# A change to a kernel

A Trainium2 kernel in Tile for eight cores. Each change is traced through the code before it is run; then its result is given, and at the end why.

## The inputs

From the reference program:

~~~python
D_MODEL = 1024
BATCH = 1
SEQ = 2048
DEPTH = 1
CTX_LEN = 256
GRID_W = 64
MIX_WIDTH = D_MODEL
CONV_WIDTH = MIX_WIDTH // 2
RG_WIDTH = MIX_WIDTH - CONV_WIDTH
CONV_K = 31
CONV_PAD = (CONV_K - 1) // 2
RG_CONV_K = 4
RG_PAD_L = RG_CONV_K // 2
RG_PAD_R = RG_CONV_K - 1 - RG_PAD_L
RG_HEADS = 8
RG_HEAD_DIM = RG_WIDTH // RG_HEADS
RG_C = 8.0
FFN_DIM = ((11 * D_MODEL // 4 + 127) // 128) * 128
FFN_CONV_K = 3
N_MOD = 6
LN_EPS = 1e-5
DEEPNORM_ALPHA = (2.0 * DEPTH) ** 0.25
DEEPNORM_BETA = (8.0 * DEPTH) ** -0.25
COL_CONV_GATE = CONV_WIDTH
COL_RG_X = 2 * CONV_WIDTH
COL_RG_GATE = 2 * CONV_WIDTH + RG_WIDTH
IN_COLS = 2 * CONV_WIDTH + 2 * RG_WIDTH
kernel_name = "hybrid_conformer_rglru_dit_trunk"
~~~

The reference program's inputs, by name, type and shape, before any split over the cores:

~~~text
x: bfloat16 [1, 2048, 1024]
c: bfloat16 [1, 1024]
ctx: bfloat16 [1, 256, 1024]
c_ctx: bfloat16 [1024]
w_ada: bfloat16 [1, 1024, 6144]
b_ada: bfloat16 [1, 6144]
w_in: bfloat16 [1, 1024, 2048]
conv_w: bfloat16 [1, 31, 512]
conv_b: bfloat16 [1, 512]
conv_ln_g: bfloat16 [1, 512]
conv_ln_b: bfloat16 [1, 512]
rg_conv_w: bfloat16 [1, 4, 512]
rg_conv_b: bfloat16 [1, 512]
rg_wa: bfloat16 [1, 2, 8, 64, 64]
rg_ba: bfloat16 [1, 2, 512]
rg_wx: bfloat16 [1, 2, 8, 64, 64]
rg_bx: bfloat16 [1, 2, 512]
rg_lambda: bfloat16 [1, 2, 512]
w_out: bfloat16 [1, 1024, 1024]
ln1_g: bfloat16 [1, 1024]
ln1_b: bfloat16 [1, 1024]
ffn_up: bfloat16 [1, 1024, 5632]
ffn_dw: bfloat16 [1, 3, 3, 5632]
ffn_dw_b: bfloat16 [1, 5632]
ffn_down: bfloat16 [1, 2816, 1024]
ln2_g: bfloat16 [1, 1024]
ln2_b: bfloat16 [1, 1024]
~~~

## The kernel

This version passes the check below. Parts that the changes do not touch are left out, as marked.

~~~python
from concourse import bass, mybir
from concourse.masks import make_identity
BF = mybir.dt.bfloat16
F32 = mybir.dt.float32
A = mybir.ActivationFunctionType
O = mybir.AluOpType
E = mybir.EngineType
G = [list(range(8))]
ALPHA = 2.0 ** 0.25
EPS = 1e-5
DBG = None
def input_shard_spec():
    s8 = ("core_a", "core_b", "hbm")
    return {
        "x": (None, s8, None),
        "ctx": (None, s8, None),
        "conv_w": (None, None, s8),
        "conv_b": (None, s8),
        "rg_conv_w": (None, None, s8),
        "rg_conv_b": (None, s8),
        "rg_wa": (None, None, s8, None, None),
        "rg_ba": (None, None, s8),
# ... lines 23 to 26 left out
def kernel(tc, ins, outs):
    nc = tc.nc
    with tc.manual_schedule(engines={E.PE, E.Activation, E.DVE, E.Pool}):
        body(tc, nc, ins, outs[0])
def body(tc, nc, ins, out):
    def dbg(name, ap):
        if DBG is None:
            return
        d = nc.dram_tensor(name, list(ap.shape), ap.dtype)
        nc.sync.dma_start(out=d[tuple(slice(None) for _ in ap.shape)], in_=ap)
        DBG.append(name)
    def xchg(dst, items):
        with tc.collective(replica_groups=G, shared_outs=[dst], sems=1) as cc:
            (r,) = cc.sems
            tot = 0
            for o, i, form, pat, sizes in items:
                tot += cc.remote_dma_broadcast_einops(o, i, remote_sem=r, sizes=sizes, **{form: pat})
            cc.wait_inc(r, tot, acquire=[dst])
    def a2a(dst, o, i):
        xchg(dst, [(o, i, "rearrange", "R p S c -> S p R c", None)])
    def gather(dst, o, i):
        xchg(dst, [(o, i, "repeat", "R p f -> S p R f", None)])
# ... lines 49 to 53 left out
    ):
        def bank(i, dt=F32, shape=None):
            return pp.tile(shape or [128, 512], dt, name=f"pb{i}", tag=f"pb{i}")
        def hold(ap):
            nc.vector.memset(ap, 0.0)
        ident = cp.tile([128, 128], BF, name="ident")
        make_identity(nc, ident[:])
        eps = cp.tile([128, 1], F32, name="eps")
        nc.vector.memset(eps[:], EPS)
        ones_bd = cp.tile([128, 128], BF, name="ones_bd")
# ... lines 64 to 66 left out
        id64 = cp.tile([128, 64], BF, name="id64")
        nc.vector.tensor_tensor(id64[:], ident[:, 0:64], ident[:, 64:128], O.add)
        id32 = cp.tile([128, 32], BF, name="id32")
        nc.vector.tensor_tensor(id32[:], id64[:, 0:32], id64[:, 32:64], O.add)
        WU = cp.tile([128, 8, 704], BF, name="WU")
        DW = cp.tile([128, 6, 9, 32], BF, name="DW")
        DWB = cp.tile([128, 4, 6], F32, name="DWB")
        P3c = cp.tile([128, 32], F32, name="P3c")
        A2 = cp.tile([128, 8, 4], F32, name="A2")
        A2f = A2[:].rearrange("p r b -> p (r b)")
        LT = cp.tile([128, 2, 1024], BF, name="LT")
        LTd = cp.tile([128, 2, 512], BF, name="LTd")
        h2s = cp.tile([128, 2, 8, 128], BF, name="h2s")
        xr1 = cp.tile([128, 2, 1024], BF, name="xr1")
        A2b = cp.tile([128, 32], BF, name="A2b")
        junk = cp.tile([128, 1], F32, name="junk")
        def warm(func):
            nc.scalar.activation(junk[:], eps[:], func)
        with tc.sbuf_pool(name="mix", bufs=1) as mp:
            cin = mp.tile([128, 2, 8], BF, name="cin")
# ... lines 87 to 89 left out
            wadaA = mp.tile([128, 8, 256], BF, name="wadaA")
            nc.sync.dma_start(out=wadaA[:], in_=wada_src[:, :, bass.ds(pid * 256, 256)])
            PbA = mp.tile([2, 128], BF, name="PbA")
# ... lines 93 to 95 left out
            x_sb = mp.tile([128, 2, 1024], BF, name="x_sb", tag="x_sb")
# ... lines 97 to 101 left out
            ctx_sb = mp.tile([32, 1024], BF, name="ctx_sb")
            nc.scalar.dma_start(out=ctx_sb[:], in_=ins["ctx"][0])
            warm(A.Silu)
            win = [mp.tile([128, 8, 512], BF, name=f"win{i}", tag=f"win{i}") for i in range(4)]
            win_src = ins["w_in"][0].rearrange("(k p) n -> p k n", p=128)
            def load_win(i, n):
                c0 = 256 * n
                nc.sync.dma_start(
                    out=win[i][:, :, c0 : c0 + 256], in_=win_src[:, :, 512 * i + c0 : 512 * i + c0 + 256]
                )
            load_win(2, 0)
            P1 = mp.tile([40, 128], BF, name="P1")
# ... lines 114 to 116 left out
            nc.gpsimd.dma_start(out=P1d[37:38], in_=ins["rg_ba"][:])
            nc.gpsimd.dma_start(out=P1d[38:39], in_=ins["rg_bx"][:])
            nc.gpsimd.dma_start(out=P1d[39:40], in_=ins["rg_lambda"][:])
            nc.gpsimd.dma_start(out=P1d[35:36], in_=ins["conv_b"][:].unsqueeze(1).to_broadcast([1, 2, 64]))
            nc.gpsimd.dma_start(out=P1d[0:31], in_=ins["conv_w"][0].unsqueeze(1).to_broadcast([31, 2, 64]))
            XL = mp.tile([128, 2056], BF, name="XL")
            XC = mp.tile([128, 264], BF, name="XC")
            nc.gpsimd.memset(XL[:, 0:2], 0.0)
            nc.gpsimd.memset(XL[:, 2048:2056], 0.0)
            nc.gpsimd.memset(XC[:, 0:2], 0.0)
            nc.gpsimd.memset(XC[:, 256:264], 0.0)
            U = mp.tile([128, 8, 158], BF, name="U")
            nc.gpsimd.memset(U[0:64, 0, 0:15], 0.0)
            nc.gpsimd.memset(U[64:128, 7, 143:158], 0.0)
            WA = mp.tile([128, 2, 128], BF, name="WA")
            nc.vector.memset(WA[:], 0.0)
            WAc = mp.tile([128, 2, 64], BF, name="WAc")
            wadaB = mp.tile([128, 8, 512], BF, name="wadaB")
            P3 = mp.tile([36, 128], BF, name="P3")
            P2 = mp.tile([9, 2, 352], BF, name="P2")
            PB = mp.tile([6, 128], BF, name="PB")
            nc.gpsimd.memset(PB[:], 0.0)
            def load_wadaB():
                hold(wadaB[:, 0, 0:512:256])
                for n in range(2):
                    c0 = 256 * n
                    nc.sync.dma_start(
                        out=wadaB[:, :, c0 : c0 + 256], in_=wada_src[:, :, bass.ds(2048 + c0 + pid * 512, 256)]
                    )
                nc.sync.dma_start(
                    out=P3[32:36, :],
                    in_=ins["b_ada"][:, bass.ds(2048 + pid * 512, 512)].rearrange("o (m n) -> (o m) n", m=4),
                )
            def load_params():
                hold(P3[0:8, 0:2])
                for i, nm in enumerate(["ln1_g", "ln1_b"]):
                    nc.sync.dma_start(out=P3[8 * i : 8 * i + 8, :], in_=ins[nm][0, :].rearrange("(k p) -> k p", p=128))
                for i, nm in enumerate(["conv_ln_g", "conv_ln_b"]):
                    nc.sync.dma_start(
                        out=P3[16 + 8 * i : 24 + 8 * i, :].rearrange("r (q c) -> r q c", q=2),
                        in_=ins[nm][0, :].rearrange("(r c) -> r c", c=64).unsqueeze(1).to_broadcast([8, 2, 64]),
                    )
                nc.sync.dma_start(
                    out=P2[:],
                    in_=ins["ffn_dw"][0].rearrange("a b (g c) -> (a b) g c", g=2)[:, :, bass.ds(pid * 352, 352)],
                )
                for g in range(2):
                    b_src = ins["ffn_dw_b"]
                    nc.sync.dma_start(
                        out=PB[3 * g : 3 * g + 2, :],
                        in_=b_src[0, bass.ds(2816 * g + pid * 352, 256)].rearrange("(i c) -> i c", c=128),
                    )
                    nc.sync.dma_start(
                        out=PB[3 * g + 2 : 3 * g + 3, 0:96], in_=b_src[:, bass.ds(2816 * g + 256 + pid * 352, 96)]
                    )
            wo_src = ins["w_out"][0].rearrange("(r p) d -> p r d", p=64)
            WO = {}
            def load_wo(i, t):
                WO[i] = mp.tile([128, 4, 1024], BF, name=f"WO{i}", tag=t)
                hold(WO[i][:, 0, 0:2])
                for q in range(2):
                    nc.sync.dma_start(out=WO[i][64 * q : 64 * q + 64], in_=wo_src[:, 4 * i : 4 * i + 4, :])
            up_src = ins["ffn_up"][0].rearrange("(k p) (g n) -> p k g n", p=128, g=2)
            def load_late():
                hold(WU[:, 0, 0:704:64])
                for g in range(2):
                    for c0, n, d0 in ((0, 256, 256 * g), (256, 64, 512 + 64 * g), (320, 32, 640 + 32 * g)):
                        nc.sync.dma_start(out=WU[:, :, d0 : d0 + n], in_=up_src[:, :, g, bass.ds(pid * 352 + c0, n)])
                hold(LT[:, :, 0])
                for i, nm in enumerate(["ln1_g", "ln1_b"]):
                    nc.sync.dma_start(out=LT[:, i, :], in_=ins[nm][:, :].to_broadcast([128, 1024]))
            cc16 = mp.tile([128, 2, 8], BF, name="cc16")
# ... lines 189 to 191 left out
            bA = mp.tile([128, 2], F32, name="bA")
# ... lines 193 to 203 left out
            a1 = mp.tile([128, 4], F32, name="a1")
            for m in range(2):
                nc.vector.tensor_scalar(a1[:, 2 * m : 2 * m + 2], a1p[:, 2 * m : 2 * m + 2], bA[:, m : m + 1], None, O.add)
            A1 = mp.tile([128, 8, 4], F32, name="A1")
# ... lines 208 to 219 left out
            xT = mp.tile([128, 8, 2, 128], BF, name="xT")
            ctxT = mp.tile([128, 8, 32], BF, name="ctxT")
# ... lines 222 to 231 left out
            hT = mp.tile([128, 8, 2, 144], BF, name="hT")
            nc.vector.tensor_scalar(A1f[:, 8:16, :], A1f[:, 8:16, :], 1.0, None, O.add)
            for k in range(8):
                o, i = hT[:, k, :, 0:128], xT[:, k]
                if k % 3 == 2:
                    nc.scalar.activation(o, i, A.Identity, scale=A1f[:, 8 + k, 0:1], bias=A1f[:, k, 0:1])
                else:
                    nc.vector.tensor_scalar(o, i, A1f[:, 8 + k, 0:1], A1f[:, k, 0:1], O.mult, O.add)
            ctm = mp.tile([128, 8, 32], BF, name="ctm")
            nc.gpsimd.tensor_tensor(ctm[:], ctxT[:], A1f[:, 8:16, 1:2].to_broadcast([128, 8, 32]), O.mult)
            for h in range(2):
                nc.gpsimd.tensor_tensor(
                    hT[:, :, h, 128:144],
                    ctm[:, :, 16 * h : 16 * h + 16],
                    A1f[:, 0:8, 1:2].to_broadcast([128, 8, 16]),
                    O.add,
                )
            for n in range(5):
                mm(bank(6 + n % 2)[:], lhsT=ident[:], rhs=x_sb[:, 0, 0:512], start=True, stop=True)
            rx = mp.tile([128, 8, 144], BF, name="rx")
            for g, (s0, n) in enumerate(((0, 3), (3, 3), (6, 2))):
                ps = bank(g)
                pv = ps[:, 0:432].rearrange("p (s c) -> p s c", s=3)
                for s in range(n):
                    w0 = 64 * (s0 + s)
                    for k in range(8):
                        for h in range(2):
                            mm(
                                pv[64 * h : 64 * h + 64, s, :],
                                lhsT=win[2][:, k, w0 : w0 + 64],
                                rhs=hT[:, k, h, :],
                                start=k == 0,
                                stop=k == 7,
                            )
                nc.scalar.copy(rx[:, s0 : s0 + n, :], pv[:, 0:n, :])
            pat = "R (h p) S c -> S p R h c"
            with tc.collective(replica_groups=G, shared_outs=[XL[:], XC[:]], sems=1) as cc:
# ... lines 269 to 282 left out
            P1c = mp.tile([128, 40], F32, name="P1c")
            nc.vector.tensor_copy(P1c[:], pt1[:, 0:40])
            CW = mp.tile([128, 2, 64], BF, name="CW")
# ... lines 286 to 290 left out
            sp = mp.tile([128, 4], F32, name="sp")
# ... lines 292 to 295 left out
            hb2 = mp.tile([128, 2], F32, name="hb2")
            nc.vector.tensor_scalar(hb2[:], P1c[:, 37:39], 0.5, None, O.mult)
            for d in range(2):
                sl = slice(64 * d, 64 * d + 64)
                nc.vector.tensor_copy(WA[sl, :, sl], WAc[sl])
            ax = mp.tile([128, 2, 1024], BF, name="ax")
            nc.vector.tensor_scalar(ax[:], x_sb[:], ALPHA, None, O.mult)
            CD = mp.tile([128, 31, 64], BF, name="CD")
            nc.vector.scalar_tensor_tensor(
                CD[:],
                id64[:].unsqueeze(1).to_broadcast([128, 31, 64]),
                0.5,
                P1c[:, 0:31].unsqueeze(2).to_broadcast([128, 31, 64]),
                O.mult,
                O.mult,
            )
            us = mp.tile([128, 8, 128], BF, name="us")
            tg = mp.tile([128, 8, 128], BF, name="tg")
            def proj_h(w, half, b):
                ps = bank(b).rearrange("p (s c) -> p s c", s=4)
                for s in range(4):
                    w0 = 64 * (4 * half + s)
                    for k in range(8):
                        for h in range(2):
                            mm(
                                ps[64 * h : 64 * h + 64, s, :],
                                lhsT=win[w][:, k, w0 : w0 + 64],
                                rhs=hT[:, k, h, 0:128],
                                start=k == 0,
                                stop=k == 7,
                            )
                return ps
            def cg(half):
                ps = proj_h(1, half, 3 + half)
                nc.scalar.activation(tg[:, 4 * half : 4 * half + 4, :], ps, A.Tanh, scale=0.5)
            def cv(half):
                ps = proj_h(0, half, 5 + half)
                sl = slice(4 * half, 4 * half + 4)
                nc.vector.scalar_tensor_tensor(us[:, sl, :], tg[:, sl, :], 1.0, ps, O.add, O.mult)
            pgate = {}
            def gate_mm(half):
                pg = bank(5 + half).rearrange("p (s c) -> p s c", s=4)
                for s in range(4):
                    w0 = 64 * (4 * half + s)
                    for k in range(8):
                        for q in range(2):
                            mm(
                                pg[64 * q : 64 * q + 64, s, :],
                                lhsT=win[3][:, k, w0 : w0 + 64],
                                rhs=hT[:, k, :, 64 * q : 64 * q + 64],
                                start=k == 0,
                                stop=k == 7,
                            )
                pgate[half] = pg
            L = 2304
            xr = mp.tile([128, L], BF, name="xr")
            ta = mp.tile([128, L], F32, name="ta")
            av = mp.tile([128, L], F32, name="av")
            u1 = mp.tile([128, L], BF, name="u1")
            hs = mp.tile([128, L], BF, name="hs")
            chunks = [(0, 256)] + [(256 + 512 * c, 512) for c in range(4)]
            A2s, TI = {}, {}
            def rg_conv(c):
                c0, n = chunks[c]
                src, t0, T = (XC, 0, 256) if c0 == 0 else (XL, c0 - 256, 2048)
                pc = bank((0, 1, 0, 1, 0)[c])
                for p in range(2):
                    f = src[:, t0 + 2 * p : t0 + 2 * p + n]
                    e = T - t0 + 2 * p
                    b = src[:, e - n : e][:, ::-1]
                    mm(pc[0:64, 0:n], lhsT=CW[:, p, :], rhs=f, start=p == 0, stop=p == 1)
                    mm(pc[64:128, 0:n], lhsT=CW[:, p, :], rhs=b, start=p == 0, stop=p == 1)
                sl = slice(c0, c0 + n)
                nc.vector.tensor_scalar(xr[:, sl], pc[:, 0:n], P1c[:, 36:37], None, O.add)
            def rg_gates(c):
                c0, n = chunks[c]
                sl = slice(c0, c0 + n)
                pa = bank((2, 3, 2, 0, 2)[c])
                px = bank((7, 4, 7, 1, 7)[c])
                mm(pa[:, 0:n], lhsT=WA[:, 0, :], rhs=xr[:, sl], start=True, stop=True)
                mm(px[:, 0:n], lhsT=WA[:, 1, :], rhs=xr[:, sl], start=True, stop=True)
                nc.scalar.activation(ta[:, sl], pa[:, 0:n], A.Tanh, scale=0.5, bias=hb2[:, 0:1])
                ti = TI[c] = mp.tile([128, 512], BF, name="ti", bufs=3)
                nc.scalar.activation(ti[:, 0:n], px[:, 0:n], A.Tanh, scale=0.5, bias=hb2[:, 1:2])
                nc.scalar.activation(av[:, sl], ta[:, sl], A.Exp, scale=sp[:, 1:2], bias=sp[:, 1:2])
                a2 = A2s[c] = mp.tile([128, 512], F32, name="a2", bufs=2)
                nc.gpsimd.tensor_tensor(a2[:, 0:n], av[:, sl], av[:, sl], O.mult)
                nc.scalar.activation(ta[:, sl], ta[:, sl], A.Tanh, scale=sp[:, 2:3], bias=sp[:, 2:3])
            def rg_u(c):
                c0, n = chunks[c]
                sl = slice(c0, c0 + n)
                nc.vector.scalar_tensor_tensor(u1[:, sl], TI[c][:, 0:n], 1.0, xr[:, sl], O.add, O.mult)
                nc.vector.scalar_tensor_tensor(ta[:, sl], A2s[c][:, 0:n], 1.0, ta[:, sl], O.add, O.mult)
            def rg_scan(c):
                c0, n = chunks[c]
                sl = slice(c0, c0 + n)
                sq = mp.tile([128, 512], BF, name="sq", bufs=5)
                nc.scalar.activation(sq[:, 0:n], ta[:, sl], A.Sqrt, scale=0.25)
                nc.vector.tensor_tensor(u1[:, sl], u1[:, sl], sq[:, 0:n], O.mult)
                init = 0.0 if c0 == 0 else hs[:, c0 - 1 : c0]
                nc.vector.tensor_tensor_scan(hs[:, sl], av[:, sl], u1[:, sl], init, O.mult, O.add)
            cps = []
            def conv_taps(k0, k1):
                if not cps:
                    cps.extend([bank(3), bank(4)])
                for k in range(k0, k1):
                    for h in range(2):
                        for q in range(2):
                            mm(
                                cps[h][64 * q : 64 * q + 64, :],
                                lhsT=CD[64 * h : 64 * h + 64, k, :],
                                rhs=U[64 * h : 64 * h + 64, :, 64 * q + k : 64 * q + k + 64],
                                start=k == 0,
                                stop=k == 30,
                            )
            pd = {}
            def ada2():
                pb = pd["A"] = bank(5, BF, [128, 1024])
                nc.tensor.transpose(pb[:, 0:36], P3[:], ident[0:36, 0:36])
                a2p = bank(6)
                for m in range(4):
                    for j in range(8):
                        mm(
                            a2p[:, m : m + 1],
                            lhsT=wadaB[:, j, 128 * m : 128 * m + 128],
                            rhs=cc16[:, 0:1, j],
                            start=j == 0,
                            stop=j == 7,
                        )
                nc.vector.tensor_copy(P3c[:], pb[:, 0:32])
                P3b = mp.tile([128, 4], F32, name="P3b")
                nc.vector.tensor_copy(P3b[:], pb[:, 32:36])
                a2c = mp.tile([128, 4], F32, name="a2c")
                nc.vector.tensor_tensor(a2c[:], a2p[:, 0:4], P3b[:], O.add)
                gather(A2[:], A2[:], a2c[:])
            G1r = mp.tile([128, 1024], BF, name="G1r")
            G2r = cp.tile([128, 1024], BF, name="G2r")
            def bcast_row(o, c0, b):
                for e in range(2):
                    pg = bank(b)
                    for k in range(4):
                        c = c0 + 4 * e + k
                        mm(
                            pg[:, 128 * k : 128 * k + 128],
                            lhsT=A2b[:, c : c + 1].to_broadcast([128, 128]),
                            rhs=ident[:],
                            start=True,
                            stop=True,
                        )
                    nc.scalar.copy(o[:, 512 * e : 512 * e + 512], pg[:])
            def fold(e, i, j):
                e.tensor_tensor(WO[i][:, j], WO[i][:, j], G1r[:], O.mult)
            DWc = cp.tile([128, 6, 10], F32, name="DWc")
            DWn = mp.tile([128, 6], F32, name="DWn")
            def dw_params():
                P2x = mp.tile([9, 2, 128], BF, name="P2x")
                nc.vector.tensor_copy(P2x[:, 0, :].rearrange("p (g c) -> p g c", g=2), P2[:, :, 256:320])
                for o in range(2):
                    nc.vector.tensor_copy(
                        P2x[:, 1, 64 * o : 64 * o + 64].rearrange("p (g c) -> p g c", g=2), P2[:, :, 320:352]
                    )
                pb = bank(7, BF, [128, 1024])
                blocks = [P2[:, 0, 0:128], P2[:, 0, 128:256], P2[:, 1, 0:128], P2[:, 1, 128:256], P2x[:, 0, :], P2x[:, 1, :]]
                for b in range(6):
                    nc.tensor.transpose(pb[:, 10 * b : 10 * b + 9], blocks[b], ident[0:9, 0:9])
                nc.tensor.transpose(pb[:, 64:70], PB[:], ident[0:6, 0:6])
                nc.vector.tensor_copy(DWc[:, :, 0:9], pb[:, 0:60].rearrange("p (b r) -> p b r", r=10)[:, :, 0:9])
                nc.vector.tensor_copy(DWn[:], pb[:, 64:70])
            cg(0)
            cg(1)
            rg_conv(0)
            load_wadaB()
            for n in range(2):
                hold(win[3][:, 0, 256 * n : 256 * n + 2])
                load_win(3, n)
            load_params()
            rg_conv(1)
            cv(0)
            rg_gates(0)
            cv(1)
            a2a(U[:], U[:, :, 15:143], us[:])
            rg_gates(1)
            rg_conv(2)
            rg_u(0)
            rg_conv(3)
            ada2()
            rg_gates(2)
            rg_u(1)
            rg_conv(4)
            gate_mm(0)
            rg_u(2)
            nc.vector.tensor_copy(U[64:128, :, 0:15], U[0:64, :, 128:143])
            nc.vector.tensor_copy(U[0:64, :, 143:158], U[64:128, :, 15:30])
            nc.vector.tensor_copy(U[0:64, 1:8, 0:15], U[64:128, 0:7, 128:143])
            nc.vector.tensor_copy(U[64:128, 0:7, 143:158], U[0:64, 1:8, 15:30])
            load_wo(2, "win2")
            load_wo(3, "win1")
            load_wo(0, "win0")
            rg_gates(3)
            nc.vector.tensor_copy(A2b[:], A2f)
            conv_taps(0, 4)
            rg_gates(4)
            bcast_row(G1r[:], 0, 6)
            conv_taps(4, 12)
            gate_mm(1)
            load_wo(1, "win3")
            conv_taps(12, 20)
            dw_params()
            conv_taps(20, 31)
            rg_u(3)
            for j in range(4):
                fold(nc.vector, 2, j)
            rg_u(4)
            for j in range(2):
                fold(nc.gpsimd, 3, j)
            warm(A.Sqrt)
            for c in range(5):
                rg_scan(c)
            yv = mp.tile([128, 8, 2, 64], BF, name="yv")
            nc.scalar.activation(
                yv[:, :, 0, :], cps[0][:].rearrange("p (s t) -> p s t", s=8), A.Identity, bias=P1c[:, 35:36]
            )
            nc.vector.tensor_scalar(
                yv[:, :, 1, :], cps[1][:].rearrange("p (s t) -> p s t", s=8), P1c[:, 35:36], None, O.add
            )
            YC = mp.tile([128, 8, 128], BF, name="YC")
            a2a(YC[:], YC[:], yv[:].rearrange("p s h t -> p s (h t)"))
            warm(A.Gelu_apprx_tanh)
            gate = mp.tile([128, 8, 128], BF, name="gate")
            for half in range(2):
                sl = slice(4 * half, 4 * half + 4)
                nc.scalar.activation(gate[:, sl, :], pgate[half], A.Gelu_apprx_tanh)
            ysq = mp.tile([128, 8, 128], BF, name="ysq")
            hsum = mp.tile([128, 8, 128], BF, name="hsum")
            fw = hs[:, 256:L].rearrange("p (b sh q t) -> p b sh q t", b=2, sh=8, q=2)
            bw = hs[:, 256:L][:, ::-1].rearrange("p (b sh q t) -> p b sh q t", b=2, sh=8, q=2)
            for b in range(2):
                ph = bank(b)
                for q in range(2):
                    mm(ph[64 * q : 64 * q + 64, :], lhsT=ident[:, 0:64], rhs=fw[:, b, :, q, :], start=True, stop=False)
                for q in range(2):
                    mm(ph[64 * q : 64 * q + 64, :], lhsT=ident[:, 64:128], rhs=bw[:, b, :, q, :], start=False, stop=True)
                nc.scalar.copy(hsum[:, 4 * b : 4 * b + 4, :], ph[:].rearrange("p (s c) -> p s c", s=4))
            YH = mp.tile([128, 8, 128], BF, name="YH")
            a2a(YH[:], YH[:], hsum[:])
            warm(A.Sqrt)
            for j in range(2, 4):
                fold(nc.vector, 3, j)
            for j in range(4):
                fold(nc.vector, 0, j)
            for j in range(4):
                fold(nc.gpsimd, 1, j)
            nc.vector.tensor_tensor(ysq[:], YC[:], YC[:], O.mult)
            st = bank(2)
            for r in range(8):
                mm(st[:, 0:128], lhsT=ones_bd[:], rhs=YC[:, r, :], start=r == 0, stop=r == 7)
            st2 = bank(7)
            for r in range(8):
                mm(st2[:, 0:128], lhsT=ones_bd[:], rhs=ysq[:, r, :], start=r == 0, stop=r == 7)
            m2 = mp.tile([128, 128], F32, name="m2")
            nc.scalar.activation(m2[:], st[:, 0:128], A.Square)
            var = mp.tile([128, 128], F32, name="var")
            nc.vector.scalar_tensor_tensor(var[:], m2[:], -1.0, st2[:, 0:128], O.mult, O.add)
            nc.scalar.activation(var[:], var[:], A.Sqrt, bias=eps[:])
            warm(A.Silu)
            rsb = mp.tile([128, 128], BF, name="rsb")
            with nc.allow_low_precision(reason="the factor multiplies a bf16 operand"):
                nc.vector.reciprocal(rsb[:], var[:])
            nm = mp.tile([128, 128], BF, name="nm")
            nc.vector.scalar_tensor_tensor(nm[:], st[:, 0:128], -1.0, rsb[:], O.mult, O.mult)
            yn = mp.tile([128, 8, 128], BF, name="yn")
            ycv = mp.tile([128, 8, 128], BF, name="ycv")
            for r0 in range(0, 8, 2):
                sl = slice(r0, r0 + 2)
                nc.vector.tensor_tensor(yn[:, sl], YC[:, sl], rsb[:].unsqueeze(1).to_broadcast([128, 2, 128]), O.mult)
                nc.vector.tensor_tensor(yn[:, sl], yn[:, sl], nm[:].unsqueeze(1).to_broadcast([128, 2, 128]), O.add)
            for r in range(8):
                nc.scalar.activation(
                    ycv[:, r, :], yn[:, r, :], A.Silu, scale=P3c[:, 16 + r : 17 + r], bias=P3c[:, 24 + r : 25 + r]
                )
            warm(A.Sqrt)
            yrg = mp.tile([128, 8, 128], BF, name="yrg")
            for half in range(2):
                sl = slice(4 * half, 4 * half + 4)
                nc.vector.tensor_tensor(yrg[:, sl], YH[:, sl], gate[:, sl], O.mult)
            dbg("ycv", ycv[:])
            dbg("yrg", yrg[:])
            t1p = [[bank(0), bank(1)], [bank(3), bank(4)]]
            for q in range(2):
                for dh in range(2):
                    mm(
                        t1p[q][dh][:],
                        lhsT=ident[:],
                        rhs=ax[:, q, 512 * dh : 512 * dh + 512],
                        start=True,
# ... lines 591 to 593 left out
            def w_out(r, last=False):
                y = yrg if r >= 8 else ycv
                for dh in range(2):
                    for q in range(2):
                        mm(
                            t1p[q][dh][:],
                            lhsT=y[64 * q : 64 * q + 64, r % 8, :],
                            rhs=WO[r // 4][64 * q : 64 * q + 64, r % 4, 512 * dh : 512 * dh + 512],
                            start=False,
                            stop=last,
                            skip_group_check=True,
                        )
            for r in range(8, 16):
                w_out(r)
            hg = cp.tile([128, 8], F32, name="hg")
            hb = cp.tile([128, 8], F32, name="hb")
            nc.vector.scalar_tensor_tensor(hg[:], A2f[:, 16:24], 1.0, P3c[:, 0:8], O.add, O.mult)
            nc.vector.scalar_tensor_tensor(hb[:], A2f[:, 16:24], 1.0, P3c[:, 8:16], O.add, O.mult)
            nc.vector.tensor_tensor(hb[:], hb[:], A2f[:, 8:16], O.add)
            load_late()
            for sg in range(4):
                for i in range(4):
                    p = 32 * ((i + sg) % 4)
                    nc.gpsimd.tensor_copy(DWB[p : p + 32, sg, :], DWn[32 * i : 32 * i + 32, :])
            for r in range(8):
                w_out(r, r == 7)
            bst = cp.tile([128, 2, 2, 6], F32, name="bst")
            mv = cp.tile([128, 2, 2], F32, name="mv")
            sd = cp.tile([128, 2, 3], F32, name="sd")
            xh = cp.tile([128, 2, 1024], BF, name="xh")
            def stats(q):
                for dh in range(2):
                    nc.vector.bn_stats(bst[:, q, dh, :], t1p[q][dh][:])
                nc.vector.bn_aggr(mv[:, q, :], bst[:, q])
                nc.scalar.activation(sd[:, q, 0:1], mv[:, q, 1:2], A.Sqrt, bias=eps[:])
            def inv(q):
                nc.vector.reciprocal(sd[:, q, 1:2], sd[:, q, 0:1])
                nc.vector.scalar_tensor_tensor(sd[:, q, 2:3], mv[:, q, 0:1], -1.0, sd[:, q, 1:2], O.mult, O.mult)
            def norm(q):
                nc.scalar.activation(xh[:, q, 512:1024], t1p[q][1][:], A.Identity, scale=sd[:, q, 1:2], bias=sd[:, q, 2:3])
                nc.vector.tensor_scalar(xh[:, q, 0:512], t1p[q][0][:], sd[:, q, 1:2], sd[:, q, 2:3], O.mult, O.add)
            def h2_out(q):
                tp = [bank((2, 6)[q] + d, BF, [128, 4, 128]) for d in ((0, 3) if q == 0 else (0, 1))]
                for k in range(8):
                    nc.tensor.transpose(tp[k // 4][:, k % 4, :], xh[:, q, 128 * k : 128 * k + 128], ident[:])
                for k in range(8):
                    o, i = h2s[:, q, k, :], tp[k // 4][:, k % 4, :]
                    if k >= 4:
                        nc.scalar.activation(o, i, A.Identity, scale=hg[:, k : k + 1], bias=hb[:, k : k + 1])
                    else:
                        nc.vector.tensor_scalar(o, i, hg[:, k : k + 1], hb[:, k : k + 1], O.mult, O.add)
            stats(0)
            inv(0)
            norm(0)
            stats(1)
            h2_out(0)
            inv(1)
            norm(1)
            h2_out(1)
        with tc.sbuf_pool(name="ffn", bufs=1) as fp:
            HH = [fp.tile([128, 8, 512], BF, name="H2", tag="H2", bufs=4) for _ in range(4)]
            order = (0, 2, 1, 3)
            H2 = {}
            def h2_gather(n):
                i = order[n]
                v = HH[n][:].rearrange("p R (k c) -> p R k c", k=8)
                H2[i] = v
                xchg(v, [(v, h2s[:, i % 2, :, 64 * (i // 2) : 64 * (i // 2) + 64], "repeat", "R p k t -> S p R k t", None)])
            h2_gather(0)
            z = [fp.tile([128, 34, 66], BF, name=f"z{b}") for b in range(5)]
            zs = fp.tile([128, 18, 66], BF, name="zs")
            for t in z:
                nc.gpsimd.memset(t[:, 0, :], 0.0)
                nc.gpsimd.memset(t[:, 33, :], 0.0)
                nc.gpsimd.memset(t[:, :, 0:1], 0.0)
# ... lines 669 to 672 left out
            for b in range(6):
# ... lines 674 to 678 left out
                )
            nc.vector.tensor_scalar(LT[:], LT[:], ALPHA, None, O.mult)
            for q in range(2):
                nc.gpsimd.tensor_tensor(xr1[:, q], xh[:, q], LT[:, 0, :], O.mult)
                nc.gpsimd.tensor_tensor(xr1[:, q], xr1[:, q], LT[:, 1, :], O.add)
            XR = fp.tile([128, 4, 512], BF, name="XR")
            for h in range(2):
# ... lines 686 to 690 left out
            act = [fp.tile([128, 8, 256], BF, name=f"act{b}") for b in range(3)]
            actR = [fp.tile([128, 8, 256], BF, name=f"actR{b}") for b in range(3)]
            WD = fp.tile([128, 3, 8, 1024], BF, name="WD")
            zero = fp.tile([128, 32], BF, name="zero")
            nc.gpsimd.memset(zero[:], 0.0)
            bcast_row(G2r[:], 24, 7)
            for n in range(8):
                mm(bank(3 + n % 2)[:], lhsT=ident[:], rhs=xh[:, 0, 0:512], start=True, stop=True)
            cnt = [0]
            def evac(o, i):
                cnt[0] += 1
                if cnt[0] % 2:
                    nc.scalar.copy(o, i)
                else:
                    nc.vector.tensor_copy(o, i)
            for n, i in enumerate(order):
                for b in range(5):
                    ps = bank((6 * n + b) % 8)
                    for k in range(8):
                        mm(
                            ps[:],
                            lhsT=WU[:, k, 128 * b : 128 * b + 128],
                            rhs=H2[i][:, :, k, :],
                            start=k == 0,
                            stop=k == 7,
                        )
                    evac(z[b][:, 1 + i : 33 : 4, 1:65], ps[:].rearrange("p (R t) -> p R t", R=8))
                ps = bank((6 * n + 5) % 8)
                for k in range(8):
                    for rg in range(2):
                        mm(
                            ps[64 * rg : 64 * rg + 64, 0:256],
                            lhsT=WU[:, k, 640:704],
                            rhs=H2[i][:, 4 * rg : 4 * rg + 4, k, :],
                            start=k == 0,
                            stop=k == 7,
                        )
                evac(zs[:, 1 + i : 17 : 4, 1:65], ps[:, 0:256].rearrange("p (R t) -> p R t", R=4))
                if n == 0:
                    for i, nm in enumerate(["ln2_g", "ln2_b"]):
                        for e in range(2):
                            nc.sync.dma_start(
                                out=LTd[64 * e : 64 * e + 64, i],
                                in_=ins[nm][:, 512 * e : 512 * e + 512].to_broadcast([64, 512]),
                            )
                if n == 1:
                    hold(WD[:, :, :, 0])
                    wd_src = ins["ffn_down"][0].rearrange("(R q) d -> q R d", R=8)
                    for b in range(3):
# ... lines 740 to 749 left out
                if n >= 2:
                    for x in range(12 * (n - 2), 12 * (n - 1)):
                        e = nc.vector if x % 3 == 0 else nc.gpsimd
                        e.tensor_tensor(WD[:, x // 8, x % 8], WD[:, x // 8, x % 8], G2r[:], O.mult)
            def tile_mm(ps, sg, i, zt, zg, db, tap, r0):
                dy, dx = divmod(tap, 3)
                p, q = 32 * ((i + sg) % 4), 32 * zg
                mm(
                    ps[sg][p : p + 32, :],
                    lhsT=DW[q : q + 32, db, tap, :],
                    rhs=zt[q : q + 32, r0 + dy : r0 + dy + 8, dx : dx + 64],
                    start=tap == 0,
                    stop=tap == 8,
                )
            def conv_block(b, b0):
                ps = [bank(b0 + i) for i in range(4)]
                for tap in range(9):
                    for sg in range(4):
                        for i in range(4):
                            tile_mm(ps, sg, i, z[b], i, b, tap, 8 * sg)
                return ps
            def conv_rest(gate, b0):
                ps = [bank(b0 + i) for i in range(4)]
                for sg in range(4):
                    p = 32 * ((3 + sg) % 4)
                    mm(ps[sg][p : p + 32, :], lhsT=zero[p : p + 32, :], rhs=z[4][p : p + 32, 0:8, 0:64], start=True, stop=True)
                for tap in range(9):
                    for sg in range(4):
                        for i in range(2):
                            tile_mm(ps, sg, i, z[4], 2 * gate + i, 4, tap, 8 * sg)
                    for sg in range(4):
                        tile_mm(ps, sg, 2, zs, 2 * (sg // 2) + gate, 5, tap, 8 * (sg % 2))
                return ps
            def gelu(pg, b, sg):
                ge = fp.tile([128, 512], BF, name="ge", bufs=6)
                nc.scalar.activation(ge[:], pg[sg][:], A.Gelu_apprx_tanh, bias=DWB[:, sg, 3 + b : 4 + b])
                return ge
            def gmul(pu, b, sg, ge):
                nc.vector.scalar_tensor_tensor(
                    act[b][:, 2 * sg : 2 * sg + 2, :].rearrange("p c t -> p (c t)"),
                    pu[sg][:],
                    DWB[:, sg, b : b + 1],
                    ge[:],
                    O.add,
                    O.mult,
                )
# ... lines 796 to 820 left out
            def finish(i, t):
                bs = fp.tile([128, 6], F32, name="bs", bufs=2)
                v2 = fp.tile([128, 8], F32, name="v2", bufs=2)
# ... lines 824 to 832 left out
                fs = fp.tile([128, 512], BF, name="fs", bufs=2)
                ft = fp.tile([128, 512], F32, name="ft", bufs=2)
# ... lines 835 to 838 left out
                FN = fp.tile([128, 8, 512], BF, name="FN", tag="H2", bufs=4)
# ... lines 840 to 854 left out
~~~

## The check

Each version is built for the chip and then run in the instruction-level simulator with its race detector on. The run must end, and the outputs must be finite and agree with the reference within bounds. A version can fail by a data race, a semaphore race, a deadlock, NaN or inf, wrong values, a read of memory that it has not written, or a refusal by the build. The simulator fills memory that was never written with NaN and refuses most reads of bytes that still belong to an earlier tile. Tile gives a tile its slot at its first write; tiles of one tag take their slots in the order in which the code first writes them, while other ready work may be reordered; a deadlock over slots is found when the kernel is built.

## Change 1, to the kernel above

~~~diff
--- before.py
+++ after.py
@@ -132,7 +132,8 @@
             nc.vector.memset(WA[:], 0.0)
             WAc = mp.tile([128, 2, 64], BF, name="WAc")
             wadaB = mp.tile([128, 8, 512], BF, name="wadaB")
-            P3 = mp.tile([36, 128], BF, name="P3")
+            P3 = mp.tile([32, 128], BF, name="P3")
+            P3a = mp.tile([4, 128], BF, name="P3a")
             P2 = mp.tile([9, 2, 352], BF, name="P2")
             PB = mp.tile([6, 128], BF, name="PB")
             nc.gpsimd.memset(PB[:], 0.0)
@@ -144,7 +145,7 @@
                         out=wadaB[:, :, c0 : c0 + 256], in_=wada_src[:, :, bass.ds(2048 + c0 + pid * 512, 256)]
                     )
                 nc.sync.dma_start(
-                    out=P3[32:36, :],
+                    out=P3a[:],
                     in_=ins["b_ada"][:, bass.ds(2048 + pid * 512, 512)].rearrange("o (m n) -> (o m) n", m=4),
                 )
             def load_params():
@@ -246,7 +247,7 @@
                     A1f[:, 0:8, 1:2].to_broadcast([128, 8, 16]),
                     O.add,
                 )
-            for n in range(5):
+            for n in range(4):
                 mm(bank(6 + n % 2)[:], lhsT=ident[:], rhs=x_sb[:, 0, 0:512], start=True, stop=True)
             rx = mp.tile([128, 8, 144], BF, name="rx")
             for g, (s0, n) in enumerate(((0, 3), (3, 3), (6, 2))):
@@ -311,9 +312,11 @@
             )
             us = mp.tile([128, 8, 128], BF, name="us")
             tg = mp.tile([128, 8, 128], BF, name="tg")
-            def proj_h(w, half, b):
+            def proj_h(w, half, b, mid=None):
                 ps = bank(b).rearrange("p (s c) -> p s c", s=4)
                 for s in range(4):
+                    if s == 2 and mid is not None:
+                        mid()
                     w0 = 64 * (4 * half + s)
                     for k in range(8):
                         for h in range(2):
@@ -328,8 +331,8 @@
             def cg(half):
                 ps = proj_h(1, half, 3 + half)
                 nc.scalar.activation(tg[:, 4 * half : 4 * half + 4, :], ps, A.Tanh, scale=0.5)
-            def cv(half):
-                ps = proj_h(0, half, 5 + half)
+            def cv(half, mid):
+                ps = proj_h(0, half, 5 + half, mid)
                 sl = slice(4 * half, 4 * half + 4)
                 nc.vector.scalar_tensor_tensor(us[:, sl, :], tg[:, sl, :], 1.0, ps, O.add, O.mult)
             pgate = {}
@@ -391,7 +394,8 @@
                 sl = slice(c0, c0 + n)
                 sq = mp.tile([128, 512], BF, name="sq", bufs=5)
                 nc.scalar.activation(sq[:, 0:n], ta[:, sl], A.Sqrt, scale=0.25)
-                nc.vector.tensor_tensor(u1[:, sl], u1[:, sl], sq[:, 0:n], O.mult)
+                e = nc.vector if c < 2 else nc.gpsimd
+                e.tensor_tensor(u1[:, sl], u1[:, sl], sq[:, 0:n], O.mult)
                 init = 0.0 if c0 == 0 else hs[:, c0 - 1 : c0]
                 nc.vector.tensor_tensor_scan(hs[:, sl], av[:, sl], u1[:, sl], init, O.mult, O.add)
             cps = []
@@ -408,10 +412,9 @@
                                 start=k == 0,
                                 stop=k == 30,
                             )
-            pd = {}
             def ada2():
-                pb = pd["A"] = bank(5, BF, [128, 1024])
-                nc.tensor.transpose(pb[:, 0:36], P3[:], ident[0:36, 0:36])
+                pb = bank(4, BF, [128, 1024])
+                nc.tensor.transpose(pb[:, 32:36], P3a[:], ident[0:4, 0:4])
                 a2p = bank(6)
                 for m in range(4):
                     for j in range(8):
@@ -422,7 +425,6 @@
                             start=j == 0,
                             stop=j == 7,
                         )
-                nc.vector.tensor_copy(P3c[:], pb[:, 0:32])
                 P3b = mp.tile([128, 4], F32, name="P3b")
                 nc.vector.tensor_copy(P3b[:], pb[:, 32:36])
                 a2c = mp.tile([128, 4], F32, name="a2c")
@@ -430,9 +432,9 @@
                 gather(A2[:], A2[:], a2c[:])
             G1r = mp.tile([128, 1024], BF, name="G1r")
             G2r = cp.tile([128, 1024], BF, name="G2r")
-            def bcast_row(o, c0, b):
+            def bcast_row(o, c0, bs):
                 for e in range(2):
-                    pg = bank(b)
+                    pg = bank(bs[e])
                     for k in range(4):
                         c = c0 + 4 * e + k
                         mm(
@@ -442,7 +444,7 @@
                             start=True,
                             stop=True,
                         )
-                    nc.scalar.copy(o[:, 512 * e : 512 * e + 512], pg[:])
+                    nc.vector.tensor_copy(o[:, 512 * e : 512 * e + 512], pg[:])
             def fold(e, i, j):
                 e.tensor_tensor(WO[i][:, j], WO[i][:, j], G1r[:], O.mult)
             DWc = cp.tile([128, 6, 10], F32, name="DWc")
@@ -459,55 +461,51 @@
                 for b in range(6):
                     nc.tensor.transpose(pb[:, 10 * b : 10 * b + 9], blocks[b], ident[0:9, 0:9])
                 nc.tensor.transpose(pb[:, 64:70], PB[:], ident[0:6, 0:6])
+                nc.tensor.transpose(pb[:, 96:128], P3[:], ident[0:32, 0:32])
                 nc.vector.tensor_copy(DWc[:, :, 0:9], pb[:, 0:60].rearrange("p (b r) -> p b r", r=10)[:, :, 0:9])
                 nc.vector.tensor_copy(DWn[:], pb[:, 64:70])
+                nc.vector.tensor_copy(P3c[:], pb[:, 96:128])
+            def u_halo():
+                nc.vector.tensor_copy(U[64:128, :, 0:15], U[0:64, :, 128:143])
+                nc.vector.tensor_copy(U[0:64, :, 143:158], U[64:128, :, 15:30])
+                nc.vector.tensor_copy(U[0:64, 1:8, 0:15], U[64:128, 0:7, 128:143])
+                nc.vector.tensor_copy(U[64:128, 0:7, 143:158], U[0:64, 1:8, 15:30])
             cg(0)
             cg(1)
             rg_conv(0)
             load_wadaB()
-            for n in range(2):
-                hold(win[3][:, 0, 256 * n : 256 * n + 2])
-                load_win(3, n)
+            hold(win[3][:, 0, 0:2])
+            load_win(3, 0)
+            rg_conv(1)
+            rg_gates(0)
+            cv(0, lambda: (rg_gates(1), rg_u(0)))
+            rg_conv(2)
+            cv(1, lambda: (rg_u(1), rg_gates(2)))
+            a2a(U[:], U[:, :, 15:143], us[:])
+            rg_conv(3)
+            gate_mm(0)
+            rg_gates(3)
+            rg_u(2)
+            rg_conv(4)
+            ada2()
+            rg_u(3)
+            rg_gates(4)
+            u_halo()
+            hold(win[3][:, 0, 256:258])
+            load_win(3, 1)
             load_params()
-            rg_conv(1)
-            cv(0)
-            rg_gates(0)
-            cv(1)
-            a2a(U[:], U[:, :, 15:143], us[:])
-            rg_gates(1)
-            rg_conv(2)
-            rg_u(0)
-            rg_conv(3)
-            ada2()
-            rg_gates(2)
-            rg_u(1)
-            rg_conv(4)
-            gate_mm(0)
-            rg_u(2)
-            nc.vector.tensor_copy(U[64:128, :, 0:15], U[0:64, :, 128:143])
-            nc.vector.tensor_copy(U[0:64, :, 143:158], U[64:128, :, 15:30])
-            nc.vector.tensor_copy(U[0:64, 1:8, 0:15], U[64:128, 0:7, 128:143])
-            nc.vector.tensor_copy(U[64:128, 0:7, 143:158], U[0:64, 1:8, 15:30])
             load_wo(2, "win2")
             load_wo(3, "win1")
             load_wo(0, "win0")
-            rg_gates(3)
+            conv_taps(0, 8)
             nc.vector.tensor_copy(A2b[:], A2f)
-            conv_taps(0, 4)
-            rg_gates(4)
-            bcast_row(G1r[:], 0, 6)
-            conv_taps(4, 12)
+            bcast_row(G1r[:], 0, (0, 1))
+            rg_u(4)
+            conv_taps(8, 16)
             gate_mm(1)
-            load_wo(1, "win3")
-            conv_taps(12, 20)
-            dw_params()
-            conv_taps(20, 31)
-            rg_u(3)
             for j in range(4):
                 fold(nc.vector, 2, j)
-            rg_u(4)
-            for j in range(2):
-                fold(nc.gpsimd, 3, j)
+            conv_taps(16, 31)
             warm(A.Sqrt)
             for c in range(5):
                 rg_scan(c)
@@ -520,6 +518,11 @@
             )
             YC = mp.tile([128, 8, 128], BF, name="YC")
             a2a(YC[:], YC[:], yv[:].rearrange("p s h t -> p s (h t)"))
+            load_wo(1, "win3")
+            for j in range(2):
+                fold(nc.gpsimd, 3, j)
+            bcast_row(G2r[:], 24, (2, 7))
+            dw_params()
             warm(A.Gelu_apprx_tanh)
             gate = mp.tile([128, 8, 128], BF, name="gate")
             for half in range(2):
@@ -540,46 +543,22 @@
             a2a(YH[:], YH[:], hsum[:])
             warm(A.Sqrt)
             for j in range(2, 4):
-                fold(nc.vector, 3, j)
+                fold(nc.gpsimd, 3, j)
             for j in range(4):
                 fold(nc.vector, 0, j)
-            for j in range(4):
-                fold(nc.gpsimd, 1, j)
             nc.vector.tensor_tensor(ysq[:], YC[:], YC[:], O.mult)
             st = bank(2)
             for r in range(8):
                 mm(st[:, 0:128], lhsT=ones_bd[:], rhs=YC[:, r, :], start=r == 0, stop=r == 7)
             st2 = bank(7)
+            for j in range(2):
+                fold(nc.vector, 1, j)
             for r in range(8):
                 mm(st2[:, 0:128], lhsT=ones_bd[:], rhs=ysq[:, r, :], start=r == 0, stop=r == 7)
-            m2 = mp.tile([128, 128], F32, name="m2")
-            nc.scalar.activation(m2[:], st[:, 0:128], A.Square)
-            var = mp.tile([128, 128], F32, name="var")
-            nc.vector.scalar_tensor_tensor(var[:], m2[:], -1.0, st2[:, 0:128], O.mult, O.add)
-            nc.scalar.activation(var[:], var[:], A.Sqrt, bias=eps[:])
-            warm(A.Silu)
-            rsb = mp.tile([128, 128], BF, name="rsb")
-            with nc.allow_low_precision(reason="the factor multiplies a bf16 operand"):
-                nc.vector.reciprocal(rsb[:], var[:])
-            nm = mp.tile([128, 128], BF, name="nm")
-            nc.vector.scalar_tensor_tensor(nm[:], st[:, 0:128], -1.0, rsb[:], O.mult, O.mult)
-            yn = mp.tile([128, 8, 128], BF, name="yn")
-            ycv = mp.tile([128, 8, 128], BF, name="ycv")
-            for r0 in range(0, 8, 2):
-                sl = slice(r0, r0 + 2)
-                nc.vector.tensor_tensor(yn[:, sl], YC[:, sl], rsb[:].unsqueeze(1).to_broadcast([128, 2, 128]), O.mult)
-                nc.vector.tensor_tensor(yn[:, sl], yn[:, sl], nm[:].unsqueeze(1).to_broadcast([128, 2, 128]), O.add)
-            for r in range(8):
-                nc.scalar.activation(
-                    ycv[:, r, :], yn[:, r, :], A.Silu, scale=P3c[:, 16 + r : 17 + r], bias=P3c[:, 24 + r : 25 + r]
-                )
-            warm(A.Sqrt)
             yrg = mp.tile([128, 8, 128], BF, name="yrg")
             for half in range(2):
                 sl = slice(4 * half, 4 * half + 4)
                 nc.vector.tensor_tensor(yrg[:, sl], YH[:, sl], gate[:, sl], O.mult)
-            dbg("ycv", ycv[:])
-            dbg("yrg", yrg[:])
             t1p = [[bank(0), bank(1)], [bank(3), bank(4)]]
             for q in range(2):
                 for dh in range(2):
@@ -605,6 +584,32 @@
                         )
             for r in range(8, 16):
                 w_out(r)
+            m2 = mp.tile([128, 128], F32, name="m2")
+            nc.scalar.activation(m2[:], st[:, 0:128], A.Square)
+            var = mp.tile([128, 128], F32, name="var")
+            nc.vector.scalar_tensor_tensor(var[:], m2[:], -1.0, st2[:, 0:128], O.mult, O.add)
+            nc.scalar.activation(var[:], var[:], A.Sqrt, bias=eps[:])
+            warm(A.Silu)
+            rsb = mp.tile([128, 128], BF, name="rsb")
+            with nc.allow_low_precision(reason="the factor multiplies a bf16 operand"):
+                nc.vector.reciprocal(rsb[:], var[:])
+            nm = mp.tile([128, 128], BF, name="nm")
+            nc.vector.scalar_tensor_tensor(nm[:], st[:, 0:128], -1.0, rsb[:], O.mult, O.mult)
+            yn = mp.tile([128, 8, 128], BF, name="yn")
+            ycv = mp.tile([128, 8, 128], BF, name="ycv")
+            for r0 in range(0, 8, 2):
+                sl = slice(r0, r0 + 2)
+                nc.vector.tensor_tensor(yn[:, sl], YC[:, sl], rsb[:].unsqueeze(1).to_broadcast([128, 2, 128]), O.mult)
+                nc.vector.tensor_tensor(yn[:, sl], yn[:, sl], nm[:].unsqueeze(1).to_broadcast([128, 2, 128]), O.add)
+            for r in range(8):
+                nc.scalar.activation(
+                    ycv[:, r, :], yn[:, r, :], A.Silu, scale=P3c[:, 16 + r : 17 + r], bias=P3c[:, 24 + r : 25 + r]
+                )
+            warm(A.Sqrt)
+            for j in range(2, 4):
+                fold(nc.vector, 1, j)
+            dbg("ycv", ycv[:])
+            dbg("yrg", yrg[:])
             hg = cp.tile([128, 8], F32, name="hg")
             hb = cp.tile([128, 8], F32, name="hb")
             nc.vector.scalar_tensor_tensor(hg[:], A2f[:, 16:24], 1.0, P3c[:, 0:8], O.add, O.mult)
@@ -645,8 +650,8 @@
             stats(0)
             inv(0)
             norm(0)
+            h2_out(0)
             stats(1)
-            h2_out(0)
             inv(1)
             norm(1)
             h2_out(1)
@@ -693,7 +698,6 @@
             WD = fp.tile([128, 3, 8, 1024], BF, name="WD")
             zero = fp.tile([128, 32], BF, name="zero")
             nc.gpsimd.memset(zero[:], 0.0)
-            bcast_row(G2r[:], 24, 7)
             for n in range(8):
                 mm(bank(3 + n % 2)[:], lhsT=ident[:], rhs=xh[:, 0, 0:512], start=True, stop=True)
             cnt = [0]
@@ -727,6 +731,7 @@
                         )
                 evac(zs[:, 1 + i : 17 : 4, 1:65], ps[:, 0:256].rearrange("p (R t) -> p R t", R=4))
                 if n == 0:
+                    hold(LTd[:, :, 0])
                     for i, nm in enumerate(["ln2_g", "ln2_b"]):
                         for e in range(2):
                             nc.sync.dma_start(
~~~

### Trace

1. Hunks in order.
   - P3 becomes [32,128]; new P3a [4,128] takes the `b_ada` DMA.
   - Warm-up matmuls go from 5 to 4 (banks 6, 7).
   - `proj_h`/`cv` gain `mid`, called before s == 2.
   - `rg_scan` moves the u1 multiply to Pool for c >= 2.
   - `ada2` uses bank 4 and transposes P3a only; `pd` is gone.
   - `bcast_row` takes two banks and evacuates on DVE.
   - `dw_params` also transposes P3 into bank 7, columns 96:128, and writes P3c.
   - `u_halo` wraps four copies.
   - The main sequence is reordered; win3's second half, `load_params` and `load_wo(1)` move later.
   - G2r is built in the mix phase, banks 2 and 7.
   - Folds change engine and place; the conv-norm block follows `w_out(8..15)`.
   - `h2_out(0)` precedes `stats(1)`; the old G2r call goes; LTd gains a `hold`.

2. P3 and P3a. Does every row have a writer before its read? `out=P3a[:]` receives 512 values as m=4 rows of 128: [4,128], all bytes. `load_params` writes P3 rows 0:8, 8:16, 16:24 and 24:32, all 32. `load_wadaB()` comes before `ada2()`, and `load_params()` before `dw_params()`, so both transposes have sources.

3. Transpose legality. `nc.tensor.transpose(pb[:, 32:36], P3a[:], ident[0:4, 0:4])`: K=4, 128 outputs, bf16 to a bf16 tile. The Trainium skill's PSUM page warns that 2-byte transposes write in 4-byte pairs. Start 32 and count 4 make aligned pairs. In `dw_params`, count 9 at 10b zeroes only column 10b+9, which `[:, :, 0:9]` skips; the last such column is 59. Columns 64:70 and 96:128 are even starts and counts, clear of it. Bits cleared by a transpose matter to no accumulation in that bank. The reads take 32:36, 0:60 without each tenth column, 64:70 and 96:128: all written.

4. P3c moved late. Who reads it first? The `ycv` activation (columns 16..31), then `hg` and `hb`. Both are below the `dw_params()` call. Closed by `nc.vector.tensor_copy(P3c[:], pb[:, 96:128])`.

5. Banks 5 and 6. cv(0) takes bank 5 and releases it at the `us` read; `gate_mm(0)` then takes bank 5 and `pgate[0]` keeps it until the Gelu. Does anything request bank 5 between? The old `ada2` did; the new line is `pb = bank(4, BF, [128, 1024])`. Bank 6: warm-ups, cv(1), `a2p`, then `gate_mm(1)`, held to the Gelu. `bcast_row` no longer asks for 6. The next requests are in `h2_out`, after both Gelus.

6. Banks 3 and 4. cg(0), cg(1), then gates(1) pa/px inside cv(0), then `pb` of `ada2` on 4, then `cps`. The first cg Tanh instructions precede gates(1) on ScalarE. The `P3b` copy precedes `conv_taps(0, 8)`. `cps` is read by `yv` before `t1p` asks for 3 and 4.

7. Banks 0 and 1. Bank 0: conv(0), conv(2), gates(3) pa, conv(4), G1r e=0, ph(0), t1p. Bank 1: conv(1), conv(3), gates(3) px, G1r e=1, ph(1), t1p. gates(3) now precedes conv(4): could it read xr too early? It needs chunk 3, written by `rg_conv(3)` above it. Each reader is issued before the next owner, so no wait points forward.

8. Banks 2 and 7. gates(0), gates(2), gates(4), G2r e=0 / e=1, `dw_params` (7), st / st2. `st` now lives across `w_out(8..15)`, but those matmuls use 0, 1, 3, 4. `m2`, `var` and `nm` read st and st2 before `h2_out(0)` asks for 2 and 5. Closed.

9. `mid` within an open projection. Does it break a sum in bank 5? It runs before the k loop of s=2, when s=0 and s=1 have stopped, and rg_gates writes other banks (3,4 or 2,7). The later start=True clears bits, not data, and those sums are finished. rg_gates(1) needs xr chunk 1 from rg_conv(1); rg_gates(2) needs rg_conv(2), called before cv(1). On DVE, `rg_u(0)` waits for TI[0], ta and the Pool square, all issued earlier, and `us` follows.

10. Rotating tiles. `ti` has three slots: chunks 0, 1, 2, then 3 reuses chunk 0's slot after rg_u(0), and 4 reuses chunk 1's after rg_u(1). `a2` has two: chunk 2 needs rg_u(0), chunk 3 needs rg_u(1), chunk 4 needs rg_u(2). All of those calls stand earlier. `sq` has five slots for five chunks. No slot cycle.

11. Pool multiply. `e.tensor_tensor(u1[:, sl], u1[:, sl], sq...)` has only SBUF operands, legal since Pool's bar is on PSUM. The DVE scan of chunk 2 depends on Pool, and Pool only on DVE's u1 and ScalarE's `sq`. Tile inserts those semaphores. No loop.

12. win3 split. `gate_mm(0)` uses w0=0,64,128,192, ending at 256: exactly `load_win(3, 0)`. `gate_mm(1)` uses 256..511, loaded after `u_halo()` and before its call. `hold(win[3][:, 0, 256:258])` precedes the second DMA, which overwrites it, and touches no column gate_mm(0) reads. Then `load_wo(1, "win3")` follows gate_mm(1); its DVE hold waits for PE matmuls already ahead. Tags win2, win1 and win0 are re-used after rx, cg and cv(1).

13. Could a cross-core wait cycle arise? The U exchange needs `us`, whose inputs are chunks 0 and 1 work issued before it. `u_halo` waits for U; PE's `conv_taps` waits for `u_halo`. The A2 gather needs a2c, issued on DVE before `u_halo`, from P3a, wadaB and cc16. If Pool blocks in the U wait, gates(3) squares are delayed but no core's `us` needs them. YC needs the scans and taps, YH needs hsum; the Pool folds between them need WO[3] and G1r only. Collective order is U, A2, YC, YH on every core.

14. Broadcast rows. A2b copies all 32 columns of A2f after the gather; columns 0..7 serve G1r, 24..31 G2r. G2r is in `cp`, so it survives mix and feeds the WD multiply. DVE may read PSUM. The copies leave DVE order sound: A2b, matmuls, copy.

15. Folds. WO[2]: four on DVE. WO[3]: j=0,1 Pool after YC, j=2,3 Pool after YH. WO[0]: four DVE. WO[1]: j=0,1 before st2, j=2,3 after the norm. Each happens once: 16 in all. `w_out(8..15)` reads WO[2], WO[3]; `w_out(0..7)` comes after the last WO[1] fold. `yrg` is above the first w_out, `ycv` above the second group.

16. Tail. Does `h2_out(0)` before `stats(1)` take a live bank? It asks for 2 and 5; t1p[1] holds 3 and 4. `hold(LTd[:, :, 0])` precedes its DMAs, which overwrite it. `pd` has no other printed use. P3a adds a few hundred bytes per partition at most; the total cannot be formed. Lines 591-593 and the rest remain unseen.

17. Weighing: no suspicion survived. The riskiest access is the early, long-held `gate_mm(0)` bank 5 with only half of win3 loaded; `pb = bank(4, ...)` and the 0:256 load close it. The forecast is a pass, with residual risk in unseen lines and space.

Verdict before the run: it passes the check (chance of passing: 87 in 100).

### Result

The version passed the check.

## Why change 1 passed

A near version deadlocked:

~~~text
concourse.bass_interp.DeadlockException: Deadlock detected!
Tile pb5_870 (needed by I-871, InstMatmult from kernel.py::417) is waiting for a slot of tag 'pb5' (without tag= or offset=, a tile's tag is its name) of pool 'psum' (bufs=1); all of that tag's slots are held by pb5_786.
If the tiles on a line above must be live at the same time, raise bufs= for their tag or give some of them another tag.
Core 0, ins I-873, InstMatmult from kernel.py::421 deadlocked waiting for instruction I-871, InstMatmult from kernel.py::417 to start in instruction I-873
[cut]
~~~

From that version to this one:

~~~diff
--- before.py
+++ after.py
@@ -133,5 +133,6 @@
             WAc = mp.tile([128, 2, 64], BF, name="WAc")
             wadaB = mp.tile([128, 8, 512], BF, name="wadaB")
-            P3 = mp.tile([36, 128], BF, name="P3")
+            P3 = mp.tile([32, 128], BF, name="P3")
+            P3a = mp.tile([4, 128], BF, name="P3a")
             P2 = mp.tile([9, 2, 352], BF, name="P2")
             PB = mp.tile([6, 128], BF, name="PB")
@@ -145,5 +146,5 @@
                     )
                 nc.sync.dma_start(
-                    out=P3[32:36, :],
+                    out=P3a[:],
                     in_=ins["b_ada"][:, bass.ds(2048 + pid * 512, 512)].rearrange("o (m n) -> (o m) n", m=4),
                 )
@@ -412,8 +413,7 @@
                                 stop=k == 30,
                             )
-            pd = {}
             def ada2():
-                pb = pd["A"] = bank(5, BF, [128, 1024])
-                nc.tensor.transpose(pb[:, 0:36], P3[:], ident[0:36, 0:36])
+                pb = bank(4, BF, [128, 1024])
+                nc.tensor.transpose(pb[:, 32:36], P3a[:], ident[0:4, 0:4])
                 a2p = bank(6)
                 for m in range(4):
@@ -426,5 +426,4 @@
                             stop=j == 7,
                         )
-                nc.vector.tensor_copy(P3c[:], pb[:, 0:32])
                 P3b = mp.tile([128, 4], F32, name="P3b")
                 nc.vector.tensor_copy(P3b[:], pb[:, 32:36])
@@ -463,6 +462,8 @@
                     nc.tensor.transpose(pb[:, 10 * b : 10 * b + 9], blocks[b], ident[0:9, 0:9])
                 nc.tensor.transpose(pb[:, 64:70], PB[:], ident[0:6, 0:6])
+                nc.tensor.transpose(pb[:, 96:128], P3[:], ident[0:32, 0:32])
                 nc.vector.tensor_copy(DWc[:, :, 0:9], pb[:, 0:60].rearrange("p (b r) -> p b r", r=10)[:, :, 0:9])
                 nc.vector.tensor_copy(DWn[:], pb[:, 64:70])
+                nc.vector.tensor_copy(P3c[:], pb[:, 96:128])
             def u_halo():
                 nc.vector.tensor_copy(U[64:128, :, 0:15], U[0:64, :, 128:143])
~~~

The weakest place is bank 5. `gate_mm(0)` is written before `ada2()`, and its sums stay in `pgate[0]` until the Gelu that follows the YC exchange. The line that keeps this right is `pb = bank(4, BF, [128, 1024])`: bank 4's earlier owners end at the gates(1) Tanh, and `cps` takes it later.

The near version had `bank(5, BF, [128, 1024])` there, with the same call order. The message says `pb5_870`, needed by I-871, waits for tag 'pb5' held by `pb5_786`; the message gives no variable names, but counting from the hunk that starts at line 412, line 417 of the near version is the transpose in `ada2`, so `pb5_870` is its `pb`. The owner of bank 5 written just before it is `gate_mm(0)`'s tile, so that is `pb5_786`. Only the Gelu frees that tile. On ScalarE it stands behind the Tanh of `rg_gates(4)`, whose matmuls stand on PE behind the waiting transpose: a cycle. I-873, from line 421 and so an `a2p` matmul, waits behind I-871.

In the kernel before the change, `ada2()` preceded `gate_mm(0)`, so its copies freed bank 5 first. The deciding rule, one slot per tag (`bufs=1`), comes from the message; the order comes from the code. Tile finds this while building, so nothing reached a chip.

The near version's `P3[:]` transpose also precedes `load_params()`, hence rows 0 to 31 were not yet written: not run.

The trace in hindsight. Step 5 decided it: it asked whether anything requests bank 5 while `pgate[0]` lives and closed that with `bank(4, BF, [128, 1024])`; the near run confirms the danger.

False in step 13: "`us`, whose inputs are chunks 0 and 1 work". The inputs are `tg` and the cv sums in banks 5 and 6; `rg_u(0)` and `rg_u(1)` merely precede it on DVE. False there too: "YC needs the scans and taps". `yv` reads only `cps` and `P1c`; the Sqrt and scan instructions of `rg_scan` merely stand before it on ScalarE and DVE. On that step's "If Pool blocks in the U wait": by default `cc.wait_inc` itself holds no engine, so it does not delay the gates(3) squares.

Recounted and right: 16 folds, `h2_out(0)` on banks 2 and 5, the `ti` and `a2` slots. The pass settles step 16's space doubt, and the unseen lines for the simulator only.

To carry over. When a reorder lets a PSUM tile of a one-slot tag stay live longer, list every later request for that tag up to its last read, and check that the read does not stand behind work that needs the request.
